# A change to a kernel

A Trainium2 kernel in Tile for eight cores. Each change is traced through the code before it is run; then its result is given, and at the end why.

## The reference

~~~python
import math
import jax, jax.numpy as jnp
from jax import lax
import numpy as np
D_MODEL = 1024
BATCH = 1
SEQ = 256
DEPTH = 1
GRID_W = 64
WIN_H = 8
WIN_W = 16
NA_HEADS = 8
NA_HEAD_DIM = 64
NA_WIDTH = NA_HEADS * NA_HEAD_DIM
SG_GROUPS = 4
SG_GROUP_DIM = 128
SG_WIDTH = SG_GROUPS * SG_GROUP_DIM
SG_CHUNK = 128
IN_COLS = 3 * NA_WIDTH + 2 * SG_WIDTH + 2 * D_MODEL
PEER_HEADS = 8
PEER_N_KEYS = 128
PEER_N_EXPERTS = PEER_N_KEYS * PEER_N_KEYS
PEER_KEY_DIM = 256
PEER_HALF = PEER_KEY_DIM // 2
PEER_TOPK = 16
PEER_BLOCK = 128
DN_ALPHA = (2 * DEPTH) ** 0.25
DN_BETA = (8 * DEPTH) ** -0.25
LN_EPS = 1e-5
kernel_name = "hybrid_natten_sgu_peer_deepnorm"
def layer_norm(x, g, b):
    xf = x.astype(jnp.float32)
    mu = jnp.mean(xf, axis=-1, keepdims=True)
    xc = xf - mu
    var = jnp.mean(xc * xc, axis=-1, keepdims=True)
    y = xc * lax.rsqrt(var + LN_EPS)
    return (y * g.astype(jnp.float32) + b.astype(jnp.float32)).astype(x.dtype)
def neighbourhood_attention(q, k, v, rpb):
    b, s, h, dh = q.shape
    rows = s // GRID_W
    kh = min(WIN_H, rows)
    kw = WIN_W
    qg = q.reshape(b, rows, GRID_W, h, dh)
    kg = k.reshape(b, rows, GRID_W, h, dh)
    vg = v.reshape(b, rows, GRID_W, h, dh)
    cols = np.arange(GRID_W)
    col_start = np.clip(cols - kw // 2, 0, GRID_W - kw)
    col_idx = col_start[:, None] + np.arange(kw)[None, :]
    dc = col_idx - cols[:, None] + (WIN_W - 1)
    scale = dh ** -0.5
    def row_block(r):
        rs = jnp.clip(r - kh // 2, 0, rows - kh)
        q_r = lax.dynamic_index_in_dim(qg, r, axis=1, keepdims=False)
        k_r = lax.dynamic_slice_in_dim(kg, rs, kh, axis=1)[:, :, col_idx]
        v_r = lax.dynamic_slice_in_dim(vg, rs, kh, axis=1)[:, :, col_idx]
        dr = rs + jnp.arange(kh) - r + (WIN_H - 1)
        bias = rpb[:, dr[None, :, None], dc[:, None, :]]
        logits = jnp.einsum('bqhd,bkqwhd->bhqkw', q_r, k_r).astype(jnp.float32) * scale
        logits = logits + bias.astype(jnp.float32)[None]
        p = jax.nn.softmax(logits.reshape(b, h, GRID_W, kh * kw), axis=-1)
        p = p.reshape(b, h, GRID_W, kh, kw).astype(v.dtype)
        return jnp.einsum('bhqkw,bkqwhd->bqhd', p, v_r)
    out = lax.map(row_block, jnp.arange(rows))
    return out.transpose(1, 0, 2, 3, 4).reshape(b, s, h * dh)
def spatial_gating(u, v, norm_g, norm_b, w_s, b_s):
    b, s, _ = u.shape
    n = s // SG_CHUNK
    v = layer_norm(v, norm_g, norm_b)
    vc = v.reshape(b, n, SG_CHUNK, SG_GROUPS, SG_GROUP_DIM)
    mixed = jnp.einsum('gpq,bnqgc->bnpgc', w_s, vc) + b_s.T[None, None, :, :, None]
    return u * mixed.reshape(b, s, SG_WIDTH)
def peer_layer(x, wq, subkeys1, subkeys2, u_tab, v_tab):
    b, s, d = x.shape
    xb = x.reshape(b * s // PEER_BLOCK, PEER_BLOCK, d)
    def block(xt):
        q = (xt @ wq).reshape(PEER_BLOCK, PEER_HEADS, PEER_KEY_DIM)
        s1 = jnp.einsum('thd,nd->thn', q[..., :PEER_HALF], subkeys1).astype(jnp.float32)
        s2 = jnp.einsum('thd,nd->thn', q[..., PEER_HALF:], subkeys2).astype(jnp.float32)
        v1, i1 = lax.top_k(s1, PEER_TOPK)
        v2, i2 = lax.top_k(s2, PEER_TOPK)
        cand = (v1[..., :, None] + v2[..., None, :]).reshape(PEER_BLOCK, PEER_HEADS, PEER_TOPK * PEER_TOPK)
        vals, pos = lax.top_k(cand, PEER_TOPK)
        e1 = jnp.take_along_axis(i1, pos // PEER_TOPK, axis=-1)
        e2 = jnp.take_along_axis(i2, pos % PEER_TOPK, axis=-1)
        ids = e1 * PEER_N_KEYS + e2
        g = jax.nn.softmax(vals, axis=-1)
        a = jnp.einsum('td,thkd->thk', xt, u_tab[ids])
        hid = (jax.nn.gelu(a.astype(jnp.float32)) * g).astype(xt.dtype)
        return jnp.einsum('thk,thkd->td', hid, v_tab[ids])
    return lax.map(block, xb).reshape(b, s, d)
def setup_float32(seed: int = 0) -> dict:
    key = jax.random.key(0)
    ks = jax.random.split(key, 20)
    f32 = jnp.float32
    nrm = lambda k, shp, sc: jax.random.normal(k, shp, f32) * sc
    L = DEPTH
    return {
        "x": nrm(ks[0], (BATCH, SEQ, D_MODEL), 1.0),
        "w_in": nrm(ks[1], (L, D_MODEL, IN_COLS), D_MODEL ** -0.5),
        "na_rpb": nrm(ks[2], (L, NA_HEADS, 2 * WIN_H - 1, 2 * WIN_W - 1), 0.1),
        "sg_norm_g": 1.0 + nrm(ks[3], (L, SG_WIDTH), 0.02),
        "sg_norm_b": nrm(ks[4], (L, SG_WIDTH), 0.02),
        "sg_spatial_w": nrm(ks[5], (L, SG_GROUPS, SG_CHUNK, SG_CHUNK), SG_CHUNK ** -0.5),
        "sg_spatial_b": 1.0 + nrm(ks[6], (L, SG_GROUPS, SG_CHUNK), 0.02),
        "w_branch_na": nrm(ks[7], (L, NA_WIDTH, D_MODEL), NA_WIDTH ** -0.5),
        "w_branch_sg": nrm(ks[8], (L, SG_WIDTH, D_MODEL), SG_WIDTH ** -0.5),
        "w_out": nrm(ks[9], (L, D_MODEL, D_MODEL), DN_BETA * D_MODEL ** -0.5),
        "ln1_g": 1.0 + nrm(ks[10], (L, D_MODEL), 0.02),
        "ln1_b": nrm(ks[11], (L, D_MODEL), 0.02),
        "peer_wq": nrm(ks[12], (L, D_MODEL, PEER_HEADS * PEER_KEY_DIM), D_MODEL ** -0.5),
        "peer_subkeys1": nrm(ks[13], (L, PEER_N_KEYS, PEER_HALF), PEER_HALF ** -0.5),
        "peer_subkeys2": nrm(ks[14], (L, PEER_N_KEYS, PEER_HALF), PEER_HALF ** -0.5),
        "peer_u": nrm(ks[15], (L, PEER_N_EXPERTS, D_MODEL), D_MODEL ** -0.5),
        "peer_v": nrm(ks[16], (L, PEER_N_EXPERTS, D_MODEL), DN_BETA),
        "ln2_g": 1.0 + nrm(ks[17], (L, D_MODEL), 0.02),
        "ln2_b": nrm(ks[18], (L, D_MODEL), 0.02),
    }
def reference_float32(x, w_in, na_rpb, sg_norm_g, sg_norm_b, sg_spatial_w, sg_spatial_b,
              w_branch_na, w_branch_sg, w_out, ln1_g, ln1_b, peer_wq, peer_subkeys1,
              peer_subkeys2, peer_u, peer_v, ln2_g, ln2_b):
    b, s, _ = x.shape
    splits = np.cumsum([NA_WIDTH, NA_WIDTH, NA_WIDTH, SG_WIDTH, SG_WIDTH, D_MODEL]).tolist()
    for l in range(DEPTH):
        proj = x @ w_in[l]
        q, k, v, su, sv, ga, gb = jnp.split(proj, splits, axis=-1)
        hd = (b, s, NA_HEADS, NA_HEAD_DIM)
        y_na = neighbourhood_attention(q.reshape(hd), k.reshape(hd), v.reshape(hd), na_rpb[l])
        y_sg = spatial_gating(jax.nn.gelu(su), jax.nn.gelu(sv), sg_norm_g[l], sg_norm_b[l],
                              sg_spatial_w[l], sg_spatial_b[l])
        merged = jax.nn.sigmoid(ga) * (y_na @ w_branch_na[l]) + jax.nn.sigmoid(gb) * (y_sg @ w_branch_sg[l])
        x = layer_norm(DN_ALPHA * x + merged @ w_out[l], ln1_g[l], ln1_b[l])
        y_peer = peer_layer(x, peer_wq[l], peer_subkeys1[l], peer_subkeys2[l], peer_u[l], peer_v[l])
        x = layer_norm(DN_ALPHA * x + y_peer, ln2_g[l], ln2_b[l])
    return x
_drawn_inputs = setup_float32
def setup_float32(seed=0):
    import zlib
    import numpy as np
    out = dict(_drawn_inputs(seed))
    spreads = {}
    factors = {'na_rpb': 2.869,
     'sg_norm_g': 3.716,
     'sg_norm_b': 3.712,
     'sg_spatial_b': 3.512,
     'ln2_g': 2.87,
     'ln2_b': 2.903}
    for name, (base, spread) in spreads.items():
        noise = np.random.default_rng([zlib.crc32(name.encode()), seed]).standard_normal(out[name].shape)
        drawn = base * np.exp(spread * noise) if base else spread * noise
        out[name] = __import__('jax').numpy.asarray(drawn.astype(out[name].dtype))
    for name, factor in factors.items():
        out[name] = (out[name] * factor).astype(out[name].dtype)
    return out
def setup_inputs():
    return {k: jnp.asarray(v).astype(jnp.bfloat16) for k, v in setup_float32(0).items()}
def reference(**inputs):
    out = reference_float32(**{k: v.astype(jnp.float32) for k, v in inputs.items()})
    return jax.tree.map(lambda v: v.astype(jnp.bfloat16), out)
~~~

## The kernel

This version passes the check below. Parts that the changes do not touch are left out, as marked.

~~~python
import numpy as np
import concourse.bass as bass
import concourse.tile as tile
from concourse import mybir
from concourse.masks import make_identity
AF = mybir.ActivationFunctionType
ALU = mybir.AluOpType
AX = mybir.AxisListType
BF = mybir.dt.bfloat16
F32 = mybir.dt.float32
HF = mybir.dt.float16
RG = [list(range(8))]
ALPHA = 2.0 ** 0.25
# ... lines 14 to 33 left out
def _constants():
# ... lines 35 to 42 left out
    sel = np.zeros((128, 2, 32))
    for a in range(2):
        sel[p, a, 16 * a + p % 16] = 1.0
    m4 = (p[:, None] % 32 == p[None, :] % 32) / 1024.0
    one = np.ones((128, 64))
    exp4 = (p[:, None] == p[None, :] // 32) * 1.0
    perm = np.zeros((128, 32))
    q = np.arange(32)
    perm[q, 16 * (q % 2) + q // 2] = 1.0
    return np.concatenate([idn, flip, msk, sel.reshape(128, 64), m4, one, exp4, perm], 1).astype(ml_dtypes.bfloat16)
def kernel(tc, ins, outs):
    nc = tc.nc
    out = outs[0]
    V, S, G, T, SY = nc.vector, nc.scalar, nc.gpsimd, nc.tensor, nc.sync
    def after(inst, dep, why):
        tc.add_manual_dep(inst.ins, dep.ins.name, mybir.DependencyInfo(
            mybir.DependencyClass.Sync, mybir.DependencyReason.DATA), reason=why)
    cst_d = nc.inline_tensor(_constants(), name="consts")
    pid_s = SY.partition_id()
    pid_a = S.partition_id()
    with tc.sbuf_pool(name="sb", bufs=1) as sb, tc.sbuf_pool(name="un", bufs=10) as un:
        p1_cm = tc.sbuf_pool(name="p1", bufs=1)
        UT = sb.tile([128, 16, 8, 128], BF, name="UT")
        VV = sb.tile([128, 16, 1024], BF, name="VV")
        lnp = sb.tile([128, 4, 256], BF, name="lnp")
        cst = sb.tile([128, 928], BF, name="cst")
        idb, flip, msk = cst[:, 0:128], cst[:, 128:256], cst[:, 256:512]
# ... lines 70 to 75 stand in the diff
        dum = sb.tile([128, 1], F32, name="dum")
        wqn = sb.tile([128, 8, 256], BF, name="wqn")
        kT = sb.tile([128, 2, 128], BF, name="kT")
        x1n = sb.tile([128, 256], HF, name="x1n")
        st = sb.tile([128, 4], F32, name="st")
# ... lines 81 to 92 stand in the diff
        wsv = p1.tile([128, 8, 64], BF, name="wsv")
        wqk = p1.tile([128, 8, 128], BF, name="wqk")
        wv = p1.tile([128, 8, 64], BF, name="wv")
        wsu = p1.tile([128, 8, 64], BF, name="wsu")
        wg = p1.tile([128, 8, 256], BF, name="wg")
        wb = p1.tile([128, 8, 128], BF, name="wb")
        wo = p1.tile([128, 1024], BF, name="wo")
        wsT = p1.tile([128, 128], BF, name="wsT")
        nat = p1.tile([128, 3, 128], BF, name="nat")
        bia = p1.tile([128, 2, 256], BF, name="bia")
        bsb = p1.tile([128, 128], BF, name="bsb")
        gr = p1.tile([1, 128], BF, name="gr")
        xn = p1.tile([32, 1024], BF, name="xn")
        lr = p1.tile([4, 4, 256], BF, name="lr")
        zw = p1.tile([128, 256], BF, name="zw")
        ET = mybir.EngineType
        with tc.manual_schedule(engines={ET.PE, ET.Activation, ET.DVE, ET.SP, ET.Pool}):
            w_in = ins["w_in"][0].rearrange("(k p) c -> p k c", p=128)
            x2 = ins["x"][0]
            rpb = ins["na_rpb"][0, 0]
            def bias_load(eng, a, rr):
                src = bass.AP(rpb.tensor, rpb.offset + (7 - 2 * a - rr) * 31 - 48, [[1, 64], [31, 4], [1, 64]])
                eng.dma_start(bia[64 * rr:64 * rr + 64, a, :].rearrange("p (r c) -> p r c", r=4), src)
            V.memset(dum[:], 0.5)
            S.activation(dum[:], dum[:], AF.Gelu_apprx_tanh)
            SY.dma_start_transpose(xT[:], x2)
            S.dma_start(wsv[:], w_in[:, :, bass.ds(pid_a * 64 + 2048, 64)])
            S.dma_start(wqk[:, :, 0:64], w_in[:, :, bass.ds(pid_a * 64, 64)])
            S.dma_start(wqk[:, :, 64:128], w_in[:, :, bass.ds(pid_a * 64 + 512, 64)])
            SY.dma_start(wsu[:], w_in[:, :, bass.ds(pid_s * 64 + 1536, 64)])
            SY.dma_start(cst[:], cst_d[:, :])
            for a in range(2):
                for rr in range(2):
                    bias_load(SY, a, rr)
            SY.dma_start(wv[:], w_in[:, :, bass.ds(pid_s * 64 + 1024, 64)])
            SY.dma_start(nat[:, 0, :], ins["sg_spatial_w"][0, 0])
            V.memset(zw[:], 0.0)
            for a in range(2):
                V.memset(RT[a][:], 0.0)
            V.memset(eps[:], EPS)
            V.memset(epa[:], EPS / ALPHA ** 2)
            with tc.collective(replica_groups=RG, sems=16, shared_outs=[
                    stA[:], yA[:], zr[0][:], zr[1][:], XA[:], RT[0][:], RT[1][:], LA[0][:], LA[1][:],
                    yr[0][0][:], yr[0][1][:], yr[1][0][:], yr[1][1][:], oA[0][0][:], oA[0][1][:], oA[1][0][:], oA[1][1][:]]) as cc:
                sems = list(cc.sems)
                def send(i, dst, src, **pat):
                    inc = cc.remote_dma_broadcast_einops(dst, src, remote_sem=sems[i], **pat)
# ... lines 140 to 150 stand in the diff
                    S.activation(nv[:], nv[:], AF.Sqrt, bias=ep[:], scale=-1.0)
                    if after_sqrt:
                        after_sqrt(nv[:])
                    zc = pool.tile([128, 256], F32, name="zc" + tag)
                    V.scalar_tensor_tensor(zc[:], z, ps[:, 0:1], lnp[:, gi, :], ALU.subtract, ALU.mult)
                    rv = pool.tile([128, 1], F32, name="rv" + tag)
                    V.reciprocal(rv[:], nv[:])
                    V.scalar_tensor_tensor(o_bf, zc[:], rv[:], lnp[:, gi + 1, :], ALU.mult, ALU.add)
                    return zc, rv
                with tc.psum_pool(name="pa", bufs=1) as pa:
                    def warm(n):
                        w_ps = pa.tile([128, 256], F32, name="g")
                        for i in range(n):
                            T.matmul(w_ps[:], zw[:, 0:128], zw[:], start=True, stop=True)
                    warm(16)
                    pv_t = pa.tile([128, 512], F32, name="pv")
                    sv_ps = pv_t[:, 0:128].rearrange("p (a c) -> p a c", a=2)
                    v_ps = pv_t[:, 128:256].rearrange("p (a c) -> p a c", a=2)
                    su_t = pa.tile([128, 256], F32, name="su")
                    su_ps = su_t[64:128, :]
                    qk_ps = pa.tile([64, 2, 256], F32, name="pq")
                    for a in range(2):
                        for k in range(8):
                            T.matmul(sv_ps[:, a, :], xT[:, k, 128 * a:128 * a + 128], wsv[:, k, :],
                                     start=(a == 0 and k == 0), stop=(k == 7), skip_group_check=True)
                    for j in range(2):
                        for k in range(8):
                            T.matmul(qk_ps[:, j, :], wqk[:, k, 64 * j:64 * j + 64], xT[:, k, :],
                                     start=(k == 0 and j == 0), stop=(k == 7), skip_group_check=True)
                    for k in range(8):
                        T.matmul(su_ps, wsu[:, k, :], xT[:, k, :], start=(k == 0), stop=(k == 7))
                    svg = p1.tile([128, 2, 64], F32, name="svg")
                    sq = p1.tile([128, 2, 64], F32, name="sq")
                    for a in range(2):
                        S.activation(svg[:, a, :], sv_ps[:, a, :], AF.Gelu_apprx_tanh, accum_out=st[:, a:a + 1])
                    for a in range(2):
                        sq_i = S.activation(sq[:, a, :], svg[:, a, :], AF.Square, accum_out=st[:, 2 + a:3 + a])
                    send(0, stA[:], st[:], repeat="R p f -> S p R f")
                    HOLD = "keep the DMA rings free for the exchange"
                    wg_d = [w_in[:, :, bass.ds(pid_s * 128 + 2560 + 1024 * j, 128)] for j in range(2)]
                    after(SY.dma_start(wg[:, :, 0:128], wg_d[0]), sq_i, HOLD)
                    SY.dma_start(bsb[:], ins["sg_spatial_b"][0].broadcast_to([128, 128]))
                    SY.dma_start(gr[:, 0:64], ins["sg_norm_g"][:, :])
                    SY.dma_start(gr[:, 64:128], ins["sg_norm_b"][:, :])
# ... lines 195 to 200 stand in the diff
                    uts = {}
                    def load_u(n1):
                        uts[n1] = un.tile([128, 1024], BF, name="uu", bufs=10)
                        return SY.dma_start(uts[n1][:], u_d[:, n1, :])
                    qT = p1.tile([64, 256], HF, name="qT")
                    kTh = p1.tile([64, 256], HF, name="kTh")
                    vh = p1.tile([128, 2, 64], HF, name="vh")
                    sug = p1.tile([128, 256], HF, name="sug")
                    V.tensor_scalar(qT[:], qk_ps[:, 0, :], 0.125, None, ALU.mult)
                    V.tensor_copy(kTh[:], qk_ps[:, 1, :])
                    S.activation(sug[64:128, :], su_ps, AF.Gelu_apprx_tanh)
                    lg_ps = pa.tile([128, 512], F32, name="w", bufs=2)
                    for a in range(2):
                        T.matmul(lg_ps[:, 256 * a:256 * a + 256], idb, msk, start=(a == 0), stop=False, skip_group_check=True)
                    for a in range(2):
                        T.matmul(lg_ps[:, 256 * a:256 * a + 256], qT[:, 128 * a:128 * a + 128], kTh[:], start=False, stop=False, skip_group_check=True)
                    T.matmul(lg_ps[:], flip, bia[:].rearrange("p a k -> p (a k)"), start=False, stop=True, skip_group_check=True)
                    for a in range(2):
                        for k in range(8):
                            T.matmul(v_ps[:, a, :], xT[:, k, 128 * a:128 * a + 128], wv[:, k, :],
                                     start=False, stop=(k == 7), skip_group_check=True)
                    lg = lg_ps[:].rearrange("p (a k) -> p a k", a=2)
                    nmx = p1.tile([128, 2], F32, name="nmx")
# ... lines 224 to 250 left out
                    n_ps = pa.tile([128, 128], BF, name="u_ps", bufs=2)
# ... lines 252 to 268 left out
                    pt_ps = pa.tile([128, 2, 256], HF, name="pv")
                    for a in range(2):
                        for kt in range(2):
                            T.transpose(pt_ps[:, kt, 128 * a:128 * a + 128], ex[:, a, 128 * kt:128 * kt + 128], idh[:])
                    warm(2)
                    gb_ps = pa.tile([128, 2], F32, name="u_ps", bufs=2)
                    for i in range(2):
                        T.matmul(gb_ps[64:128, i:i + 1], gr[:, 64 * i:64 * i + 64], oneb[0:1, 0:1], start=(i == 0), stop=True,
                                 skip_group_check=True)
                    rw_ps = pa.tile([128, 128], F32, name="su")
                    T.matmul(rw_ps[64:128, :], oneb, wsT[:], start=True, stop=True)
                    newton(8)
                    S.copy(gbf[64:128], gb_ps[64:128, :])
                    vnb = p1.tile([128, 2, 64], HF, name="vnb")
                    for a in range(2):
                        V.tensor_scalar(vnb[:, a, :], svg[:, a, :], mean[:, a:a + 1], ri[:, a:a + 1], ALU.subtract, ALU.mult)
                    pT = p1.tile([128, 2, 256], HF, name="pT")
                    V.tensor_copy(pT[:], pt_ps[:])
                    mx_ps = pa.tile([128, 2, 128], F32, name="pq")
                    for a in range(2):
                        T.matmul(mx_ps[64:128, a, :], vnb[:, a, :], wsT[:], start=(a == 0), stop=True, skip_group_check=True)
                    pv_ps = pa.tile([64, 256], F32, name="w", bufs=2)
                    for kt in range(2):
# ... lines 292 to 311 stand in the diff
                                 start=(k == 0), stop=(k == 7), skip_group_check=True)
                    for k in range(8):
                        T.matmul(g_ps[:, 1, :], wg[:, k, 128:256], xT[:, k, :], start=False, stop=(k == 7), skip_group_check=True)
# ... lines 315 to 352 stand in the diff
                                 start=True, stop=True)
                        S.copy(lnp[:, 2 * i:2 * i + 2, :], l_ps[:])
                    n_ps = pa.tile([128, 2, 128], BF, name="u_ps", bufs=2)
                    for i in range(2):
                        T.transpose(n_ps[:, i, :], nat[:, 1 + i, :], idb)
                    S.copy(kT[:], n_ps[:])
                    z_ps = pa.tile([128, 256], F32, name="su")
# ... lines 360 to 401 stand in the diff
                    for q in range(3, 16):
# ... lines 403 to 409 stand in the diff
                        q_ps = pb.tile([128, 256], F32, name="m", bufs=2)
                        for j in range(8):
                            T.matmul(q_ps[:], wqn[:, 2 * (j % 4) + j // 4, 128 * i:128 * i + 128],
                                     XA[:, j, :, :].rearrange("p r t -> p (r t)"),
                                     start=(j == 0), stop=(j == 7))
                        (V.tensor_copy, S.copy)[i](qh[:, i].rearrange("p a t -> p t a"), q_ps[:].rearrange("p (t a) -> p t a", a=2))
                    def scores(a):
                        sc_ps = pb.tile([128, 2, 128], F32, name="m", bufs=2)
                        for i in range(2):
                            T.matmul(sc_ps[:, i, :], qh[:, i, a, :], kT[:, i, :], start=(i == 0), stop=True, skip_group_check=True)
                        sa = p2.tile([128, 2, 128], F32, name=f"s12{a}")
                        (V.tensor_copy, S.copy)[a](sa[:], sc_ps[:])
                        s12.append(sa)
                    Ag = p2.tile([128, 16, 256], HF, name="Ag")
                    def a_mm(n4):
                        a_ps = pb.tile([128, 4, 256], F32, name="g", bufs=2)
                        for i in range(4):
                            n1 = 4 * n4 + i
                            for dc in range(8):
                                T.matmul(a_ps[:, i, :], UT[:, n1, dc, :],
                                         XA[:, dc, :, :].rearrange("p r t -> p (r t)"),
                                         start=(dc == 0), stop=(dc == 7))
# ... lines 432 to 434 left out
                    def a_half(a, hook=None):
                        a_ps = pb.tile([128, 4, 128], F32, name="u_ps", bufs=2)
                        for i in range(4):
                            if hook and i == 2:
                                hook()
                            for dc in range(8):
                                T.matmul(a_ps[:, i, :], UT[:, 12 + i, dc, :],
                                         XA[:, dc, :, :].rearrange("p r t -> p (r t)")[:, a::2],
                                         start=(i == 0 and dc == 0), stop=(dc == 7), skip_group_check=True)
                        S.activation(Ag[:, 12:16, a::2], a_ps[:], AF.Gelu_apprx_tanh)
# ... lines 445 to 486 left out
                    def masks(a, s, vv, c16, ev, E, Eb):
# ... lines 488 to 502 left out
                                        E1m[:].rearrange("p (c n) -> p c n", c=8).unsqueeze(1).broadcast_to([128, NJ, 8, 16]), ALU.mult)
                        tot = 0
                        for g in range(2):
                            tot += cc.remote_dma_broadcast_einops(RT[a][64 * g:64 * g + 64, :, g, :], Rt[a][64 * g:64 * g + 64],
                                                                  remote_sem=sems[4 + a], rearrange="R t S r n -> S (R r) t n")
                        cc.wait_inc(sems[4 + a], tot, acquire=[RT[a][:]])
                        V.tensor_tensor(Lt[a][:, 0:NI, :], mk[:], Eb[:].unsqueeze(1).broadcast_to([128, NI, 128]), ALU.mult)
                        tot = 0
                        for g in range(2):
                            tot += cc.remote_dma_broadcast_einops(LA[a][64 * g:64 * g + 64], Lt[a][64 * g:64 * g + 64],
                                                                  remote_sem=sems[6 + a], repeat="R t r n -> S (R r) t n")
                        cc.wait_inc(sems[6 + a], tot, acquire=[LA[a][:]])
                    hid = [p2.tile([128, 16, 128], HF, name=f"hid{a}") for a in range(2)]
                    for a in range(2):
                        G.memset(Rt[a][:, :, NR:NP, :], 0.0)
                        G.memset(Lt[a][:, NR:NP, :], 0.0)
                    def g_part(a, h):
                        g_p = pb.tile([128, 32, 2, 16], F32, name="g", bufs=2)
                        for t in range(32):
                            T.matmul(g_p[:, t].rearrange("p q n -> p (q n)"), LA[a][:, 32 * h + t, :],
                                     RT[a][:, 32 * h + t].rearrange("p q n -> p (q n)"),
                                     start=(t % 16 == 0), stop=(t % 16 == 15), skip_group_check=True)
                        for q in range(2):
# ... lines 526 to 574 stand in the diff
                            tot = 0
                            for c in (2 * g, 2 * g + 1):
                                tot += cc.remote_dma_broadcast_einops(oA[a][g][:, 256 * (c % 2):256 * (c % 2) + 256],
                                                                      ob[32 * c + 16 * a:32 * c + 16 * a + 16, :],
                                                                      remote_sem=sems[12 + 2 * a + g], repeat="R t f -> S (R t) f")
                            cc.wait_inc(sems[12 + 2 * a + g], tot, acquire=[oA[a][g][:]])
                            SY.dma_start(out[0].rearrange("(t a) d -> a t d", a=2)[a][:, 512 * g:512 * g + 512], oA[a][g][:])
                    def expert_cols(a, h, lo, n, hooks):
                        y_ps = pb.tile([128, n], F32, name="u_ps", bufs=2)
                        for n1 in range(16):
                            if n1 in hooks:
# ... lines 586 to 593 stand in the diff
                        for i, (lo, n) in enumerate(pieces):
                            tot += expert_cols(a, h, lo, n, {} if i else hooks)
                        cc.wait_inc(sems[8 + 2 * a + h], tot, acquire=[yr[a][h][:]])
                    expert_out(0, 0)
                    expert_out(0, 1, {1: lambda: g_part(1, 0), 7: lambda: g_part(1, 1)})
                    held = []
                    expert_out(1, 0, {12: lambda: held.extend(tail_sum(0))})
                    expert_out(1, 1, {6: lambda: tail_out(0, tail_norm(0, *held))}, ((0, 256), (256, 256)))
                    tail_out(1, tail_norm(1, *tail_sum(1)))
~~~

## The check

Each version is built for the chip and then run in the instruction-level simulator with its race detector on. The run must end, and the outputs must be finite and agree with the reference within bounds. A version can fail by a data race, a semaphore race, a deadlock, NaN or inf, wrong values, a read of memory that it has not written, or a refusal by the build. The simulator fills memory that was never written with NaN and refuses most reads of bytes that still belong to an earlier tile. Tile gives a tile its slot at its first write; tiles of one tag take their slots in the order in which the code first writes them, while other ready work may be reordered; a deadlock over slots is found when the kernel is built.

## Change 1, to the kernel above

~~~diff
--- before.py
+++ after.py
@@ -70,6 +70,9 @@
         sel = cst[:, 512:576].rearrange("p (a t) -> p a t", a=2)
         oneb, exp4, perm = cst[:, 704:768], cst[0:4, 768:896], cst[0:32, 896:928]
         m4 = sb.tile([128, 128], F32, name="m4")
+        selr = sb.tile([128, 2, 128], F32, name="selr")
+        permr = sb.tile([32, 128], F32, name="permr")
+        x1s = sb.tile([128, 1], F32, name="x1s")
         idh = sb.tile([128, 128], HF, name="idh")
         eps = sb.tile([128, 1], F32, name="eps")
         epa = sb.tile([128, 1], F32, name="epa")
@@ -81,12 +84,12 @@
         stA = sb.tile([128, 8, 4], F32, name="stA")
         yy = sb.tile([128, 256], HF, name="yy")
         yA = sb.tile([128, 8, 256], HF, name="yA")
-        zr = [sb.tile([128, 1024], HF, name=f"zr{a}") for a in range(2)]
+        zr = [sb.tile([128, 1028], HF, name=f"zr{a}") for a in range(2)]
         x1b = sb.tile([128, 8, 32], HF, name="x1b")
         XA = sb.tile([128, 8, 8, 32], HF, name="XA")
         LA = [sb.tile([128, 64, 128], HF, name=f"LA{a}") for a in range(2)]
         RT = [sb.tile([128, 64, 2, 16], HF, name=f"RT{a}") for a in range(2)]
-        yr = [[sb.tile([128, 512], HF, name=f"yr{a}{h}") for h in range(2)] for a in range(2)]
+        yr = [[sb.tile([128, 516], HF, name=f"yr{a}{h}") for h in range(2)] for a in range(2)]
         oA = [[sb.tile([128, 512], BF, name=f"oA{a}{g}") for g in range(2)] for a in range(2)]
         p1 = p1_cm.__enter__()
         xT = p1.tile([128, 8, 256], BF, name="xT")
@@ -140,11 +143,12 @@
                     trig = cc.last_trigger
                     cc.wait_inc(sems[i], inc, acquire=[dst])
                     return trig
-                def layer_norm(pool, z, ep, s0, ps, gi, tag, o_bf, after_sqrt=None):
+                def layer_norm(pool, z, ep, sums, ps, gi, tag, o_bf, after_sqrt=None):
                     zq = pool.tile([128, 256], F32, name="zq" + tag)
                     s1 = pool.tile([128, 1], F32, name="sq" + tag)
                     S.activation(zq[:], z, AF.Square, accum_out=s1[:])
-                    T.matmul(ps[:, 0:1], m4[:], s0, start=True, stop=True, skip_group_check=True)
+                    for i, (mat, col) in enumerate(sums):
+                        T.matmul(ps[:, 0:1], mat, col, start=(i == 0), stop=True, skip_group_check=True)
                     T.matmul(ps[:, 1:2], m4[:], s1[:], start=False, stop=True, skip_group_check=True)
                     nv = pool.tile([128, 1], F32, name="nv" + tag)
                     V.tensor_scalar(nv[:], ps[:, 0:1], ps[:, 0:1], ps[:, 1:2], ALU.mult, ALU.subtract)
@@ -195,6 +199,9 @@
                     SY.dma_start(wg[:, :, 128:256], wg_d[1])
                     SY.dma_start(wb[0:64], ins["w_branch_na"][0].rearrange("(r p) c -> p r c", p=64))
                     SY.dma_start(wb[64:128], ins["w_branch_sg"][0].rearrange("(r p) c -> p r c", p=64))
+                    SY.dma_start(xn[:], x2[bass.ds(pid_s * 32, 32), :])
+                    for i, n in enumerate(("peer_subkeys1", "peer_subkeys2")):
+                        SY.dma_start(nat[:, 1 + i, :], ins[n][0])
                     u_d = ins["peer_u"][0].rearrange("(n p) d -> p n d", p=128)
                     v_d = ins["peer_v"][0].rearrange("(n p) d -> p n d", p=128)
                     wq_d = ins["peer_wq"][0].rearrange("(k p) c -> p k c", p=128)
@@ -292,20 +299,25 @@
                         T.matmul(pv_ps[:], vh[:, kt, :], pT[:, kt, :], start=(kt == 0), stop=(kt == 1))
                     V.scalar_tensor_tensor(bt[64:128], rw_ps[64:128, :], gbf[64:128, 1:2], bsb[64:128], ALU.mult, ALU.add)
                     S.copy(yy[0:64, :], pv_ps[:])
+                    for i, n in enumerate(("ln1_g", "ln1_b", "ln2_g", "ln2_b")):
+                        S.dma_start(lr[:, i, :], ins[n][0].rearrange("(c f) -> c f", c=4))
                     mxs = p1.tile([128, 2, 128], HF, name="mxs")
                     V.scalar_tensor_tensor(mxs[64:128], mx_ps[64:128], gbf[64:128, 0:1],
                                            bt[64:128].unsqueeze(1).broadcast_to([64, 2, 128]), ALU.mult, ALU.add)
                     y_i = V.tensor_tensor(yy[64:128, :], mxs[64:128].rearrange("p a b -> p (a b)"), sug[64:128, :], ALU.mult)
                     send(1, yA[:], yy[:], repeat="R p f -> S p R f")
                     after(SY.dma_start(wo[:], ins["w_out"][0]), y_i, HOLD)
-                    SY.dma_start(xn[:], x2[bass.ds(pid_s * 32, 32), :])
                     load_u(0)
-                    for i, n in enumerate(("peer_subkeys1", "peer_subkeys2")):
-                        SY.dma_start(nat[:, 1 + i, :], ins[n][0])
                     load_u(1)
-                    for i, n in enumerate(("ln1_g", "ln1_b", "ln2_g", "ln2_b")):
-                        SY.dma_start(lr[:, i, :], ins[n][0].rearrange("(c f) -> c f", c=4))
                     load_u(2)
+                    load_u(3)
+                    V.tensor_copy(m4[:], cst[:, 576:704])
+                    V.tensor_scalar(selr[:].rearrange("p a (c t) -> p a c t", c=4), sel.unsqueeze(2).broadcast_to([128, 2, 4, 32]),
+                                    1.0 / 1024.0, None, ALU.mult)
+                    V.tensor_scalar(permr[:].rearrange("p (c t) -> p c t", c=4), perm.unsqueeze(1).broadcast_to([32, 4, 32]),
+                                    1.0 / 1024.0, None, ALU.mult)
+                    xs = p1.tile([32, 1], F32, name="xs")
+                    V.tensor_reduce(xs[:], xn[:], AX.X, ALU.add)
                     g_ps = pa.tile([128, 2, 256], F32, name="g")
                     for k in range(8):
                         T.matmul(g_ps[:, 0, :], wg[:, k, 0:128], xT[:, k, :],
@@ -315,38 +327,6 @@
                     tg = p1.tile([128, 2, 256], F32, name="tg")
                     S.activation(tg[:], g_ps[:], AF.Tanh, scale=0.5)
                     V.tensor_scalar(tg[:], tg[:], 1.0, 0.5 / ALPHA, ALU.add, ALU.mult)
-                    warm(4)
-                    mn_ps = pa.tile([128, 256], F32, name="pq")
-                    ms_ps = pa.tile([128, 256], F32, name="pv")
-                    for r in range(8):
-                        T.matmul(mn_ps[:], wb[0:64, r, :], yA[0:64, r, :], start=(r == 0), stop=(r == 7))
-                        T.matmul(ms_ps[:], wb[64:128, r, :], yA[64:128, r, :], start=(r == 0), stop=(r == 7))
-                    m1 = p1.tile([128, 2, 128], HF, name="m1")
-                    m2 = p1.tile([128, 2, 128], HF, name="m2")
-                    mg = p1.tile([128, 2, 128], HF, name="mg")
-                    for a in range(2):
-                        V.tensor_tensor(m1[:, a, :], tg[:, 0, a::2], mn_ps[:, a::2], ALU.mult)
-                        V.tensor_tensor(m2[:, a, :], tg[:, 1, a::2], ms_ps[:, a::2], ALU.mult)
-                        V.tensor_tensor(mg[:, a, :], m1[:, a, :], m2[:, a, :], ALU.add)
-                    S.activation(dum[:], tg[:, 0, 0:1], AF.Square)
-                    S.activation(dum[:], dum[:], AF.Sqrt)
-                    warm(4)
-                    zb = [p1.tile([128, 1024], HF, name=f"zb{a}") for a in range(2)]
-                    tot = 0
-                    for a in range(2):
-                        for h in range(2):
-                            zp = pa.tile([128, 512], F32, name=("w", "g")[a], bufs=(2, 1)[a]) if not (a and h) else pa.tile([128, 512], F32, name="pv")
-                            T.matmul(zp[:], mg[:, a, :], wo[:, 512 * h:512 * h + 512], start=True, stop=True)
-                            zp_i = (V.tensor_copy if (a, h) == (1, 0) else S.copy)(zb[a][:, 512 * h:512 * h + 512], zp[:])
-                        tot += cc.remote_dma_broadcast_einops(zr[a][:], zb[a][:], remote_sem=sems[2], rearrange="R (S t) f -> S (R t) f")
-                    cc.wait_inc(sems[2], tot, acquire=[zr[0][:], zr[1][:]])
-                    def chunk(j):
-                        return slice(256 * (j % 4) + 128 * (j // 4), 256 * (j % 4) + 128 * (j // 4) + 128)
-                    def u_part(pool, n1, eng, tag="u_ps"):
-                        u_ps = pool.tile([128, 8, 128], BF, name=tag, bufs=2)
-                        for dc in range(8):
-                            T.transpose(u_ps[:, dc, :], uts[n1][:, chunk(dc)], idb)
-                        eng(UT[:, n1], u_ps[:])
                     for i in range(2):
                         l_ps = pa.tile([128, 2, 256], F32, name="w", bufs=2)
                         T.matmul(l_ps[:].rearrange("p a b -> p (a b)"), exp4, lr[:, 2 * i:2 * i + 2, :].rearrange("p a b -> p (a b)"),
@@ -360,42 +340,79 @@
                     for c in range(4):
                         T.matmul(z_ps[32 * c:32 * c + 32, :], perm, xn[:, 256 * c:256 * c + 256],
                                  start=True, stop=False, skip_group_check=True)
-                    V.tensor_copy(m4[:], cst[:, 576:704])
-                    after(load_u(3), zp_i, HOLD)
-                    load_u(4)
+                    warm(2)
+                    mn_ps = pa.tile([128, 256], F32, name="pq")
+                    ms_ps = pa.tile([128, 256], F32, name="pv")
+                    for r in range(8):
+                        T.matmul(mn_ps[:], wb[0:64, r, :], yA[0:64, r, :], start=(r == 0), stop=(r == 7))
+                        T.matmul(ms_ps[:], wb[64:128, r, :], yA[64:128, r, :], start=(r == 0), stop=(r == 7))
+                    m1 = p1.tile([128, 2, 128], HF, name="m1")
+                    m2 = p1.tile([128, 2, 128], HF, name="m2")
+                    mg = p1.tile([128, 2, 128], HF, name="mg")
+                    for a in range(2):
+                        V.tensor_tensor(m1[:, a, :], tg[:, 0, a::2], mn_ps[:, a::2], ALU.mult)
+                        V.tensor_tensor(m2[:, a, :], tg[:, 1, a::2], ms_ps[:, a::2], ALU.mult)
+                        V.tensor_tensor(mg[:, a, :], m1[:, a, :], m2[:, a, :], ALU.add)
+                    S.activation(dum[:], tg[:, 0, 0:1], AF.Square)
+                    S.activation(dum[:], dum[:], AF.Sqrt)
+                    warm(4)
+                    zb = [p1.tile([128, 1028], HF, name=f"zb{a}") for a in range(2)]
+                    tot = 0
+                    for a in range(2):
+                        for h in range(2):
+                            zp = pa.tile([128, 512], F32, name=("w", "g")[a], bufs=(2, 1)[a]) if not (a and h) else pa.tile([128, 512], F32, name="pv")
+                            T.matmul(zp[:], mg[:, a, :], wo[:, 512 * h:512 * h + 512], start=True, stop=True)
+                            dst, acc = zb[a][:, 512 * h:512 * h + 512], zb[a][:, 1024 + 2 * h:1026 + 2 * h].bitcast(F32)
+                            if (a, h) == (1, 0):
+                                V.tensor_scalar(dst, zp[:], 1.0, 0.0, ALU.mult, ALU.add, accum_out=acc)
+                            else:
+                                zp_i = S.activation(dst, zp[:], AF.Copy, accum_out=acc)
+                        tot += cc.remote_dma_broadcast_einops(zr[a][:], zb[a][:], remote_sem=sems[2], rearrange="R (S t) f -> S (R t) f")
+                    cc.wait_inc(sems[2], tot, acquire=[zr[0][:], zr[1][:]])
+                    def chunk(j):
+                        return slice(256 * (j % 4) + 128 * (j // 4), 256 * (j % 4) + 128 * (j // 4) + 128)
+                    def u_part(pool, n1, eng, tag="u_ps"):
+                        u_ps = pool.tile([128, 8, 128], BF, name=tag, bufs=2)
+                        for dc in range(8):
+                            T.transpose(u_ps[:, dc, :], uts[n1][:, chunk(dc)], idb)
+                        eng(UT[:, n1], u_ps[:])
+                    after(load_u(4), zp_i, HOLD)
                     load_u(5)
+                    load_u(6)
                     SY.dma_start(wqn[:], wq_d)
-                    load_u(6)
-                    u_part(pa, 0, V.tensor_copy)
-                    u_part(pa, 1, S.copy)
+                    load_u(7)
+                    u_part(pa, 0, S.copy)
+                    u_part(pa, 1, V.tensor_copy)
+                    u_part(pa, 2, V.tensor_copy, "w")
+                    u_part(pa, 3, S.copy, "w")
                     for a in range(2):
                         for c in range(4):
                             T.matmul(z_ps[32 * c:32 * c + 32, :], sel[:, a, :], zr[a][:, 256 * c:256 * c + 256],
                                      start=False, stop=(a == 1), skip_group_check=True)
-                    zs = p1.tile([128, 1], F32, name="zs")
-                    V.tensor_reduce(zs[:], z_ps[:], AX.X, ALU.add)
-                    u_part(pa, 2, V.tensor_copy)
+                    z_sums = [(permr[:], xs[:])]
+                    for a in range(2):
+                        for h in range(2):
+                            z_sums.append((selr[:, a, :], zr[a][:, 1024 + 2 * h:1026 + 2 * h].bitcast(F32)))
                     s_ps = pa.tile([128, 2], F32, name="pq")
-                    zc, rv = layer_norm(p1, z_ps[:], epa, zs[:], s_ps[:], 0, "1", x1n[:],
-                                        after_sqrt=lambda nv: (S.activation(dum[:], nv, AF.Exp), warm(6)))
+                    zc, rv = layer_norm(p1, z_ps[:], epa, z_sums, s_ps[:], 0, "1", x1n[:],
+                                        after_sqrt=lambda nv: (S.activation(dum[:], nv, AF.Exp), u_part(pa, 4, S.copy), warm(4)))
                     xt_ps = pa.tile([128, 2, 128], HF, name="pv")
                     for h in range(2):
                         T.transpose(xt_ps[:, h, :], x1n[:, 128 * h:128 * h + 128], idh[:])
                     x_i = V.tensor_copy(x1b[:].rearrange("p c (t a) -> p c a t", a=2),
                                   xt_ps[:].rearrange("p h (c a t) -> p (h c) a t", c=4, a=2))
                     send(3, XA[:], x1b[:], repeat="R p c f -> S p c R f")
-                    u_part(pa, 3, V.tensor_copy)
-                    u_part(pa, 4, S.copy)
+                    V.tensor_reduce(x1s[:], x1n[:], AX.X, ALU.add)
                     u_part(pa, 5, V.tensor_copy)
-                    warm(2)
                     u_part(pa, 6, S.copy)
-                    warm(2)
+                    u_part(pa, 7, V.tensor_copy)
+                    warm(4)
                 p1_cm.__exit__(None, None, None)
                 with tc.psum_pool(name="pb", bufs=1, reuse_waits="tile") as pb, \
                         tc.sbuf_pool(name="p2", bufs=1, reuse_waits="tile") as p2:
-                    for n1 in range(7, 16):
+                    for n1 in range(8, 16):
                         one = load_u(n1)
-                        if n1 == 7:
+                        if n1 == 8:
                             after(one, x_i, HOLD)
                     bulk = [SY.dma_start(VV[:, 2 * q:2 * q + 2, 512 * h:512 * h + 512], v_d[:, 2 * q:2 * q + 2, 512 * h:512 * h + 512])
                             for h in range(2) for q in range(8)]
@@ -403,7 +420,7 @@
                         after(bulk[q], bulk[q - 3], "pace bulk loads")
                     Lt = [p2.tile([128, NP, 128], HF, name=f"Lt{a}") for a in range(2)]
                     Rt = [p2.tile([128, 8, NP, 16], HF, name=f"Rt{a}") for a in range(2)]
-                    yb = [[p2.tile([128, 512], HF, name=f"yb{a}{h}") for h in range(2)] for a in range(2)]
+                    yb = [[p2.tile([128, 516], HF, name=f"yb{a}{h}") for h in range(2)] for a in range(2)]
                     s12 = []
                     qh = p2.tile([128, 2, 2, 128], HF, name="qh")
                     for i in range(2):
@@ -526,49 +543,54 @@
                             lo = 64 * q + 32 * h
                             V.tensor_tensor(hid[a][:, :, lo:lo + 32], g_p[:, :, q, :].rearrange("p t n -> p n t"),
                                             Ag[:, :, 2 * lo + a:2 * lo + 64:2], ALU.mult)
-                    u_part(pb, 7, S.copy)
+                    u_part(pb, 8, S.copy)
                     scores(0)
                     scores(1)
                     k0 = select_max(0)
                     k1 = select_max(1)
                     t0 = select_top(0, *k0)
                     ap0 = a_mm(0)
-                    u_part(pb, 8, S.copy)
                     u_part(pb, 9, S.copy)
+                    u_part(pb, 10, S.copy)
                     t1 = select_top(1, *k1)
                     select_norm(k0[5], t0[1])
                     ap1 = a_mm(1)
                     a_gelu(0, ap0)
                     masks(0, k0[0], k0[1], t0[0], k0[5], k0[3], k0[4])
-                    u_part(pb, 10, S.copy)
                     u_part(pb, 11, S.copy)
                     a_gelu(1, ap1)
                     select_norm(k1[5], t1[1])
                     masks(1, k1[0], k1[1], t1[0], k1[5], k1[3], k1[4])
                     u_part(pb, 12, S.copy, "m")
                     u_part(pb, 13, V.tensor_copy, "m")
-                    u_part(pb, 14, S.copy)
-                    u_part(pb, 15, V.tensor_copy)
+                    u_part(pb, 14, V.tensor_copy)
+                    u_part(pb, 15, S.copy)
                     ap2 = a_mm(2)
                     a_gelu(2, ap2)
                     a_half(0)
                     g_part(0, 0)
-                    a_half(1, lambda: g_part(0, 1))
+                    g_part(0, 1)
+                    a_half(1)
                     S.activation(dum[:], Ag[:, 15, 255:256], AF.Square)
                     S.activation(dum[:], dum[:], AF.Sqrt)
                     def tail_sum(a):
                         f_ps = pb.tile([128, 256], F32, name="m", bufs=2)
                         T.matmul(f_ps[:], idh[:], x1n[:], start=True, stop=False, skip_group_check=True)
-                        for c in range(4):
-                            T.matmul(f_ps[32 * c:32 * c + 32, :], sel[:, a, :], yr[a][c // 2][:, 256 * (c % 2):256 * (c % 2) + 256],
-                                     start=False, stop=True, skip_group_check=True)
-                        zs2 = p2.tile([128, 1], F32, name=f"zs2{a}")
-                        V.tensor_reduce(zs2[:], f_ps[:], AX.X, ALU.add)
-                        return f_ps, zs2
-                    def tail_norm(a, z2, zs2):
+                        sums = [(m4[:], x1s[:])]
+                        for h in range(2):
+                            n = (512, 256)[a and h]
+                            for off in range(0, 512, n):
+                                o = off // 256 * 258
+                                for c in range(n // 256):
+                                    cc_ = 2 * h + off // 256 + c
+                                    T.matmul(f_ps[32 * cc_:32 * cc_ + 32, :], sel[:, a, :], yr[a][h][:, o + 256 * c:o + 256 * c + 256],
+                                             start=False, stop=True, skip_group_check=True)
+                                sums.append((selr[:, a, :], yr[a][h][:, o + n:o + n + 2].bitcast(F32)))
+                        return f_ps, sums
+                    def tail_norm(a, z2, sums):
                         s_ps2 = pb.tile([128, 2], F32, name="m", bufs=2)
                         ob = p2.tile([128, 256], BF, name=f"ob{a}")
-                        layer_norm(p2, z2[:], epa, zs2[:], s_ps2[:], 2, f"2{a}", ob[:])
+                        layer_norm(p2, z2[:], epa, sums, s_ps2[:], 2, f"2{a}", ob[:])
                         return ob
                     def tail_out(a, ob):
                         for g in range(2):
@@ -586,8 +608,10 @@
                                 hooks[n1]()
                             T.matmul(y_ps[:], hid[a][:, n1, :], VV[:, n1, 512 * h + lo:512 * h + lo + n],
                                      start=(n1 == 0), stop=(n1 == 15))
-                        S.activation(yb[a][h][:, lo:lo + n], y_ps[:], AF.Copy, scale=1.0 / ALPHA)
-                        return cc.remote_dma_broadcast_einops(yr[a][h][:, lo:lo + n], yb[a][h][:, lo:lo + n],
+                        off = lo // 256 * 258
+                        S.activation(yb[a][h][:, off:off + n], y_ps[:], AF.Copy, scale=1.0 / ALPHA,
+                                     accum_out=yb[a][h][:, off + n:off + n + 2].bitcast(F32))
+                        return cc.remote_dma_broadcast_einops(yr[a][h][:, off:off + n + 2], yb[a][h][:, off:off + n + 2],
                                                               remote_sem=sems[8 + 2 * a + h], rearrange="R (S t) f -> S (R t) f")
                     def expert_out(a, h, hooks={}, pieces=((0, 512),)):
                         tot = 0
~~~

### Trace

1. The hunks in order.
- New `sb` tiles: `selr` (1024 B per partition), `permr` (512 B), `x1s` (4 B).
- `zr` widens to 1028 HF columns and `yr` to 516.
- `layer_norm` takes a list `sums` of (matrix, column) pairs, all added into `ps[:, 0:1]`.
- The `xn` and `nat[:, 1+i]` loads move earlier on SY, and the `lr` loads move to the S queue. `load_u(3)` moves up; `m4`, `selr`, `permr` and `xs` are computed on V.
- The `l_ps`, `n_ps` and `z_ps` blocks move before `mn_ps`. `zb` becomes 1028 wide, with fp32 sums in columns 1024..1027.
- `u_part` 0..7 now run in `pa` (2 and 3 on tag "w"). `x1s` is reduced there.
- `p2` loads 8..15; `yb` becomes 516 wide; the u_parts in `pb` are renumbered.
- `g_part(0, 1)` leaves the hook of `a_half(1)`. `tail_sum` returns a sums list, and `expert_cols` sends each piece with its sum.

2. Are the new first-norm sums equal to the old mean? The old code reduced each of the 128 rows of `z_ps` over 256 columns, then `m4` added rows with equal p % 32 and divided by 1024. Row 32c+t of `z_ps` is `perm` applied to `xn` plus `sel` applied to `zr[a]`. Now `xs` is the sum of all 1024 columns of `xn`. `permr` is `perm` repeated for four c and divided by 1024, so each output row 32c+t receives its token's x sum over 1024. `selr[:, a, :]` does the same for `zr`, whose columns 1024:1026 (h=0) and 1026:1028 (h=1) carry sums over 512 columns each. The five products add up to the same mean. The sums come from fp32 values before fp16 rounding, so the difference is far below the bf16 output's precision.

3. Does the accumulation in PSUM hold? `ps` column 0 receives `start=(i == 0)`, which clears the bank's bits and overwrites. The next four have start false and add; column 1 then arrives with start false on clear bits and overwrites. This is the accumulate rule of the Trainium skill's page "PSUM — Partial Sum Buffer". `permr` uses K=32 from partition 0, and the later ones K=128 from partition 0, so no two distinct row tiles write the bank side by side. All operands are F32 (`permr`, `xs`, `selr`, the bitcasts, `m4`, `x1s`), so dtypes agree.

4. Are the packed sums aligned and legal? The byte offsets in `zb` and `zr` are 2048 and 2052. In `yb` and `yr` they are 1024 for n=512, and 512 and 1028 for the two 256 pieces. All are multiples of 4. `accum_out` is an F32 SBUF column. V's `tensor_scalar` uses 1.0 mult and 0.0 add, so values are unchanged and the accumulation is an add. The sends move HF bytes with no cast, so fp32 bits survive even where the low half resembles an fp16 NaN; no compute operand reads those columns as HF (`zr` slices stop at 1024).

5. Do the split pieces and their readers match? For (a, h) = (0,0), n=512, off=0: columns 0:514 are written and sent, data is read at 0:256 and 256:512, and the sum at 512:514. For (1,1): the first piece writes 0:258; the second has lo=256, off=258, and writes 258:516. `tail_sum` picks `(512, 256)[a and h]` = 256 there, with o = 0 and 258, reading data at 0:256 and 258:514 and sums at 256:258 and 514:516. `cc_` is 2 and 3. In the other three tiles columns 514:516 are never written; the `acquire=[yr[a][h][:]]` names them, but no printed instruction reads them. Each send's count goes into `tot`, so the waits follow.

6. Does the tail mean match? `f_ps` is `x1n` through `idh` plus selected `yr`. `m4` times `x1s` covers the first part, `selr` times the piece sums the second; `yb`'s accumulator has the 1/ALPHA scale inside. `held.extend` gives (f_ps, sums), and `tail_norm` unpacks two. The late reads touch persistent `sb` tiles only.

7. Could a moved read precede its write? `m4`, `selr` and `permr` are written on V from the long-loaded `cst`, before either norm. `xn` is loaded before `xs`. `lr` is queued on S before the `exp4` matmuls, and `nat[:, 1+i]` before its transposes. `x1s` is written after `x1n` and lives in `sb`. `zp_i` is last set at (1,1), before `after(load_u(4), zp_i, HOLD)`. `chunk` and `u_part` are defined before use, including in the `after_sqrt` lambda.

8. Do the PSUM tags cycle? "w": `lg_ps`, `pv_ps`, two `l_ps`, `zp` (0,0), `zp` (0,1), u_part 2, u_part 3; each earlier tile is read by S or V without needing a later T instruction. "su": `rw_ps`, read by the `bt` line, then `z_ps`. "g": `g_ps`, whose Tanh precedes the `lnp` copies on S, then `warm(2)`, later `zp` (1,0). "pq": `mx_ps`, `mn_ps`, `s_ps`. "u_ps": `gb_ps`, `n_ps`, then parts 0, 1, 4, 5, 6, 7, each copied in that order. The `pa` total stays at 8 banks; a [128, 8, 128] BF tile is one 2 KiB bank.

9. Could the ten `uu` slots jam SY? Loads 0..9 fill them; load 10 waits for u_part 0, and load 15 for u_part 5. All are in `pa` and need only loads 0..5, which are ahead on SY. Load 8 waits on `x_i`, which depends on no later load.

10. Does the renumbering cover `UT`? `a_mm(0)` reads 0..3 and `a_mm(1)` reads 4..7, all copied in `pa`. `a_mm(2)` reads 8..11, copied before it. `a_half` reads 12..15, copied before as well.

11. Does moving `g_part(0, 1)` starve a slot? "g" goes `ap0`, `ap1`, `ap2`, g(0,0), g(0,1). The last waits for `a_gelu(2)`, issued earlier on S. Its `hid` multiply reads even columns of `Ag` rows 12..15, already written by `a_half(0)`. `g_part(1, *)` still follows `a_half(1)`, so the order is satisfied.

12. Space: `sb` grows by about 1.6 KiB, and `p2` by 32 B of `yb` before padding. `NP` is in left-out lines, so the total cannot be formed.

13. Weighing: no fault was found. The riskiest new access is the F32 view of sums carried inside HF exchange buffers; `yr[a][h][:, o + n:o + n + 2]` lands exactly on what `yb[a][h][:, off + n:off + n + 2]` wrote and sent, behind the same wait. What remains is an unseen space limit or an objection to the bitcast bytes. The forecast is a pass.

Verdict before the run: it passes the check (chance of passing: 80 in 100).

### Result

The version produced NaN or inf.

~~~text
concourse.bass_interp.WorkerFailure: Worker process crashed during simulation: 1 (exit code 1), 2 (exit code 1), 3 (exit code 1), 4 (exit code 1), 6 (exit code 1), 7 (exit code 1), 8 (exit code 1)
Worker 1 raised bass_rust.NonfiniteError: zb0_460 has 2 nan elements, 0.012159533073929961%
(The other workers' errors are in this exception's `raised`, and on stderr.)
~~~

## Trying a fix

Worker 1 reports 2 NaN elements in `zb0_460`, 0.01216 percent. That ratio gives 16448 elements, or 16 rows of 1028: one destination's slice in the `zr` send. `accum_out=acc` writes a finite fp32 sum over two HF columns, but the send reads `zb[a][:]` as HF. A low half whose fp16 exponent field is 31 with a nonzero mantissa counts as NaN. Widening `zb` and sending its packed sums under that dtype set this off; step 4 expected the bytes to pass unchecked. The send must present values that are finite under its dtype without changing bytes. An F32 view does: a pair's upper HF has the top exponent bits, so finite HF data cannot form an fp32 NaN or inf. The `yb` send repeats the slip and needs the same view.

~~~diff
--- before.py
+++ after.py
@@ -368,5 +368,5 @@
                             else:
                                 zp_i = S.activation(dst, zp[:], AF.Copy, accum_out=acc)
-                        tot += cc.remote_dma_broadcast_einops(zr[a][:], zb[a][:], remote_sem=sems[2], rearrange="R (S t) f -> S (R t) f")
+                        tot += cc.remote_dma_broadcast_einops(zr[a][:].bitcast(F32), zb[a][:].bitcast(F32), remote_sem=sems[2], rearrange="R (S t) f -> S (R t) f")
                     cc.wait_inc(sems[2], tot, acquire=[zr[0][:], zr[1][:]])
                     def chunk(j):
@@ -612,5 +612,5 @@
                         S.activation(yb[a][h][:, off:off + n], y_ps[:], AF.Copy, scale=1.0 / ALPHA,
                                      accum_out=yb[a][h][:, off + n:off + n + 2].bitcast(F32))
-                        return cc.remote_dma_broadcast_einops(yr[a][h][:, off:off + n + 2], yb[a][h][:, off:off + n + 2],
+                        return cc.remote_dma_broadcast_einops(yr[a][h][:, off:off + n + 2].bitcast(F32), yb[a][h][:, off:off + n + 2].bitcast(F32),
                                                               remote_sem=sems[8 + 2 * a + h], rearrange="R (S t) f -> S (R t) f")
                     def expert_out(a, h, hooks={}, pieces=((0, 512),)):
~~~

The sends keep their bytes, counts and partitions. The F32 views hold 514 columns for `zr`, and 257 or 129 for `yr`; the byte offsets 0 and 516 are multiples of 4. Real sums are finite, and pairs of finite HF values stay finite. The receivers read each region under its own dtype. The main risk is that the build does not accept a bitcast view as a shared destination; a later fault in the new tail could also have been hidden. Chance of passing: 80 in 100.

The patched version passed the check.

The pass confirms that the fault lay in the dtype of the sends, and that the build accepts a bitcast view as a shared destination; the patched version was not run on a chip. Both sends move the same bytes as before, so the patch quiets the check and gives up nothing of the change, its fp32 sums included. The `zb` hunk was not run alone, so the `yb` hunk is not proven necessary.

## Why change 1 failed

The deciding rule comes from the check and the message: elements are tested for finiteness in the dtype under which they are accessed. Before the change `zb` and `yb` held only real fp16 values, and the row sums stayed in F32 tiles.

Only the checker objects. By the printed code a chip would move the same bytes with or without the patch: the copy has equal source and destination dtypes, hence no cast, and the sums are read back as F32.

The trace in hindsight. Step 4 went wrong, having reached the exact place: "fp32 bits survive even where the low half resembles an fp16 NaN; no compute operand reads those columns as HF". It took a byte copy to be exempt from the test for NaN, although the check counts NaN or inf as a failure.

A count would have settled it. Per core, `zb` carries 2 × 128 × 2 = 512 low halves; at one in 32, if evenly spread, about 16 NaN patterns are expected, so passing was very unlikely. `yb` has the same pattern later; the patched version changed both sends at once, so whether `yb` alone would trip was not run.

Step 13 listed "an objection to the bitcast bytes" as a residue, yet the forecast stayed at 80. Step 8 passed over the "pv" tag, the first tiles of "su", "pq" and "u_ps" (`su_t`, `qk_ps` and the earlier `n_ps`) and, on "g", the `w_ps` of `warm(16)` and of every later `warm` call but one `warm(2)`; none bears on this result. The mean arithmetic of steps 2 and 6 and the offsets of step 5 recount correctly.

To carry over. When fp32 values are bitcast into columns of an fp16 tile that a transfer reads as fp16, count how many low halves can have an all-ones exponent; under a finiteness check by the dtype of the access, a byte-exact copy does not excuse them.
